# A change to a kernel

A Trainium2 kernel in raw Bass. Each change is traced through the code before it is run; then its result is given, and at the end why.

## The inputs

From the reference program:

~~~python
D_MODEL = 2048
BATCH = 1
SEQ = 256
DEPTH = 1
N_Q_HEADS = 16
N_KV_HEADS = 4
Q_GROUP = N_Q_HEADS // N_KV_HEADS
HEAD_DIM = 128
WINDOW = 128
BLOCK = 128
ATTN_WIDTH = N_Q_HEADS * HEAD_DIM
KV_WIDTH = N_KV_HEADS * HEAD_DIM
SSM_WIDTH = D_MODEL // 2
SSM_GROUP = 16
SSM_GROUPS = SSM_WIDTH // SSM_GROUP
SSM_STATE = 64
DT_MIN = 1e-3
DT_MAX = 1e-1
PEER_HEADS = 8
N_KEYS = 128
N_EXPERTS = N_KEYS * N_KEYS
PEER_QDIM = 256
PEER_HALF = PEER_QDIM // 2
PEER_TOPK = 16
PEER_TOKEN_BLOCK = 128
RMS_EPS = 1e-6
IN_WIDTH = ATTN_WIDTH + 2 * KV_WIDTH + SSM_WIDTH + 2 * D_MODEL
IN_SPLITS = (ATTN_WIDTH, ATTN_WIDTH + KV_WIDTH, ATTN_WIDTH + 2 * KV_WIDTH,
             ATTN_WIDTH + 2 * KV_WIDTH + SSM_WIDTH,
             ATTN_WIDTH + 2 * KV_WIDTH + SSM_WIDTH + D_MODEL)
MIX_WIDTH = D_MODEL
ATTN_WIDTH_2 = MIX_WIDTH // 2
REC_WIDTH = MIX_WIDTH - ATTN_WIDTH_2
N_ATTN_HEADS = 8
V_HEAD_DIM = ATTN_WIDTH_2 // N_ATTN_HEADS
QK_NOPE_DIM = 128
QK_ROPE_DIM = 64
Q_BLOCK = 128
def setup_inputs(seed=0):
    out = dict(first_inputs(seed))
    for name, value in second_inputs(seed + 1).items():
        if name != "x":
            out[name + "_2"] = value
    return out
def setup_inputs(seed=0):
    import zlib
    import numpy as np
    out = dict(_drawn_inputs(seed))
    spreads = {}
    factors = {'mix_norm_g': 3.569,
     'q_norm_g': 6.414,
     'k_norm_g': 6.442,
     'attn_sink': 3.943,
     'ssm_a_re': 64.0,
     'q_norm_g_2': 2.703,
     'k_head_norm_g_2': 2.68,
     'b_rgate_2': 6.192,
     'b_igate_2': 2.901,
     'ffn_norm_g_2': 7.547,
     'ssm_b_re': 2.902,
     'ssm_b_im': 2.893,
     'ssm_c_re': 2.805,
     'ssm_c_im': 2.923,
     'ffn_norm_g': 4.398,
     'conv_b_2': 3.257,
     'attn_out_norm_g_2': 2.903,
     'rec_out_norm_g_2': 2.909}
    for name, (base, spread) in spreads.items():
        noise = np.random.default_rng([zlib.crc32(name.encode()), seed]).standard_normal(out[name].shape)
        drawn = base * np.exp(spread * noise) if base else spread * noise
        out[name] = __import__('jax').numpy.asarray(drawn.astype(out[name].dtype))
    for name, factor in factors.items():
        out[name] = (out[name] * factor).astype(out[name].dtype)
    return out
~~~

## The kernel

This version passes the check below. Parts that the changes do not touch are left out, as marked.

~~~python
from contextlib import ExitStack
import numpy as np
import concourse.bass as bass
from concourse import mybir
F32 = mybir.dt.float32
I32 = mybir.dt.int32
U32 = mybir.dt.uint32
ALU = mybir.AluOpType
ACT = mybir.ActivationFunctionType
AX = mybir.AxisListType.X
ds = bass.ds
P = 128
T = 256
NT = T // P
D = 2048
KD = D // P
# ... lines 17 to 28 left out
NKEY, TOPK, PH = 128, 16, 8
UNITS = NT * PH
TOK_G = P // TOPK
GRP = P // TOK_G
RING = 8
GATHERS = 2 * UNITS * TOPK
DENSE = 32
# ... lines 36 to 51 left out
CHUNKS = 2 * PH
# ... lines 53 to 59 left out
QUERY_ORDER = [(0, 0), (1, 0)] + [(half, hd) for half in range(2) for hd in range(1, PH)]
# ... lines 61 to 69 left out
class Steps:
# ... lines 71 to 75 left out
        return self.n
    def wait(self, upto=None):
        upto = self.n if upto is None else upto
        if upto:
            self.eng.wait_ge(self.sem, upto)
    def link(self, ins):
        self.add(ins)
        self.wait()
    def clear(self):
# ... lines 85 to 94 stand in the diff
    u, g = divmod(n - 2, GRP)
    return 2 * u + g // 8 if u > 0 and g % 8 == 7 and 2 * u + g // 8 < UNITS else None
GATE_T = 8
GATE_N = P // GATE_T
GATE_AT = {101 + 2 * i: i for i in range(GATE_N)} | {136 + 2 * i: GATE_N + i for i in range(GATE_N)}
FIRST_UP = 169
NORM_2 = 269
def gate_batch_at(n):
    return GATE_AT.get(n)
def up_part_at(n):
    return min(max(n - FIRST_UP, 0) * 4 // 3, 4 * DENSE)
def two_blocks(nc, a, out):
    ctx = ExitStack()
    with ctx:
# ... lines 109 to 114 left out
        xs = sb("xs", NT * D)
        hs = sb("hs", NT * D)
        ht = sb("ht", KD * T)
        sc = sb("sc", 7168)
# ... lines 119 to 159 left out
        squares_ready = sem("squares_summed")
# ... lines 161 to 166 left out
        dve = sem("dve_steps")
# ... lines 168 to 221 left out
        stage_ready = sem("indices_ready")
        spread_ready = sem("indices_spread")
        turned = sem("indices_turned")
        stage_t_ready = sem("indices_by_row_ready")
        row_full = [sem(f"row_full{b}") for b in range(RING)]
        dots_done = sem("expert_dots")
        up_used = sem("up_rows_used")
        gelu_ready = sem("gelu_ready")
        wrep_ready = sem("weights_spread")
        v_done = sem("weights_turned")
# ... lines 232 to 238 left out
        du_evac = sem("dense_up_evacuated")
# ... lines 240 to 282 left out
        gain = sc[:, 0:D]
        def cut(base, sizes):
            at, res = base, []
# ... lines 286 to 324 left out
        key_n = big[:, 12288:14336].rearrange("p (h s c) -> p h s c", h=PH, s=2)
        kscore = wring[:, 8192:12288]
        dense_w = wring[:, 0:DENSE * T].rearrange("p (r n) -> p r n", r=DENSE)
        sdn = wring[:, 12288:16384].rearrange("p (b c) -> p b c", b=2)
        sup = wring[:, 12288:16384].rearrange("p (b r c) -> p b r c", b=2, r=4)
        hot_b = wring[:, 8192:8192 + GATE_T * P].rearrange("p (n c) -> p n c", n=GATE_T)
        gate_sb = wring[:, 9472:9984]
        hot_a = wring[:, 9216:9216 + GATE_T * DENSE].rearrange("p (n c) -> p n c", n=GATE_T)
        (rW2, rCA, rCB, rV, rIF, rTP, rPF, rIU, rPU, rP2, rIX, rIM, rGT, rSS, rAC, rGE, rWT, rWR, rDI2, rUI, rGM, rTM,
         rSL, rBL, rDO, rON, rTR, rCH, rRW, rRC, rHT, rKF, rKU, rFL) = cut(0, [256, 256, 256, 32, 32, 32, 32, 32, 16, 32, 16, 16, 32, 8, 32, 32, 16, 128, 256, 256,
                                  256, 768, 768, 1024, 2048, 128, 128, 1, 128, 4, DENSE, DENSE, DENSE, 16])
# ... lines 336 to 338 left out
        d_idx, u_idx, gate_m = usub(rDI2), usub(rUI), sub(rGM)
        tok_sel = sub(rTM).rearrange("p (t a n) -> p t a n", t=NT, a=3)
        selT = sub(rSL).rearrange("p (t a n) -> p t a n", t=NT, a=3)
        keyT = [w.rearrange("p (j c) -> p j c", j=PH) for w in (wring[:, 14336:15360], sub(rBL))]
        pqT = sub(rSL).rearrange("p (k n) -> p k n", k=3)
        w_blocks = sub(rBL).rearrange("p (b g c) -> p b g c", b=2, g=GRP)
# ... lines 345 to 347 left out
        score_of = kscore.rearrange("p (t h s c) -> p t h s c", t=NT, h=PH, s=2)
        first_scores = kscore.rearrange("p (t h s c) -> p t h s c", t=NT, h=PH, s=2)[:, :, :, 0, :]
        squares = wring[:, 12288:14336].rearrange("p (t h c) -> p t h c", t=NT, h=PH)
# ... lines 351 to 407 left out
        def _(sp):
# ... lines 409 to 442 left out
            def query_weights(r_pq, w):
                for i in range(CHUNKS):
# ... lines 445 to 447 left out
                    sp.dma_start(wslot[:, b, :], w[half * PH + hd]).then_inc(wfull[b], 16)
            query_weights(R_PQ, a["peer_w_query"])
            def dense_experts(layer, r_pq, down_t, up_t):
                sp.wait_ge(pop_dve, 5 * layer + 5)
                for r in range(DENSE):
                    b, n = r % 2, layer * DENSE + r
# ... lines 454 to 459 left out
                for m in range(DENSE):
                    b, n = m % 2, layer * DENSE + m
                    if m < 2:
                        sp.wait_ge(sdn_used, (layer + 1) * DENSE)
                    else:
                        sp.wait_ge(sup_used, n - 1)
                    for j in range(4):
                        c, r = divmod(4 * m + j, DENSE)
# ... lines 468 to 470 left out
                sp.wait_ge(sup_used, DENSE * (layer + 1))
# ... lines 472 to 499 left out
        def _(pool):
# ... lines 501 to 506 left out
            st.add(pool.affine_select(out=ident, in_=ident, compare_op=ALU.not_equal, fill=1.0, base=0,
                                      pattern=[[-1, P]], channel_multiplier=1))
            st.link(pool.iota(iota_t, pattern=[[1, T]], base=0, channel_multiplier=0,
# ... lines 510 to 530 left out
            st.link(pool.iota(dist, pattern=[[P, NT], [-1, T]], base=0, channel_multiplier=1,
                              allow_small_or_imprecise_dtypes=True))
            pool.sem_inc(dist_ready, 1)
            pool.wait_ge(dist_ready, 2)
            for sign in (1, -1):
                st.link(pool.affine_select(out=dist, in_=dist, compare_op=ALU.is_ge, fill=HUGE, base=WINDOW,
                                           pattern=[[-sign * P, NT], [sign, T]], channel_multiplier=-sign))
            pool.sem_inc(dist_ready, 1)
            def slot_free(layer, m):
                if m == 6:
                    pool.wait_ge(keys_evac, 4 * (layer + 1))
# ... lines 542 to 555 stand in the diff
                    out=gslot[:, m % RING, :], out_offset=None, in_=table[0],
                    in_offset=bass.IndirectOffsetOnAxis(ap=index, axis=0),
                    bounds_check=NKEY * NKEY - 1, oob_is_err=False).then_inc(row_full[m % RING], 16)
            def popularity_constants(layer):
                pool.wait_ge(h_ready, 2 * (layer + 1))
                st.add(pool.memset(ones_m, 1.0))
                st.add(pool.memset(below, 1.0))
                st.link(pool.iota(chan, pattern=[[0, 1]], base=0, channel_multiplier=1,
                                  allow_small_or_imprecise_dtypes=True))
                st.link(pool.affine_select(out=below, in_=below, compare_op=ALU.is_gt, fill=0.0, base=0,
                                           pattern=[[-1, P]], channel_multiplier=1))
# ... lines 567 to 584 stand in the diff
            for i in range(ROPE // 2):
                st.add(pool.memset(inv_freq[:, i:i + 1], float(
                    np.float32(ROPE_THETA) ** np.float32(-i / np.float32(ROPE // 2)))))
            st.wait()
            pool.sem_inc(consts_ready, 1)
            pool.wait_ge(c_msq, 2)
            st.link(pool.memset(causal, 0.0))
            for lo in (0, 2 * P):
                st.link(pool.affine_select(out=causal[:, lo:lo + P], in_=causal[:, lo:lo + P], compare_op=ALU.is_ge,
                                           fill=-HUGE, base=0, pattern=[[-1, P]], channel_multiplier=1))
# ... lines 595 to 598 left out
        def _(pe):
            def dense_slot(b, r, lhs, used, kt=KD, w_cols=512):
                g, per = b // 4, kt // KS
                if b % per == 0 and used is not None:
# ... lines 603 to 612 left out
            def dense_slot_T(b, r, rhs, used):
                g = b // 4
                if b % 4 == 0 and used is not None:
# ... lines 616 to 637 left out
            def scaled_tile(m, t, kk):
                n = batches[0]
                pe.wait_ge(diag_ready, 2 * m + t + 1)
                if n >= 2:
                    pe.wait_ge(tb_evac, n - 1)
                for j in range(4):
                    c = (kk * 4 + j) * P
                    mm = pe.matmul(tb[n % 2][:, j * P:(j + 1) * P], x[:, t, c:c + P], h[:, t, 0:P], start=True,
                                   stop=True)
                mm.then_inc(tb_filled, 1)
                batches[0] += 1
            def slots_by_tile(bs, r, lhs, used, kt, bank):
                pe.wait_ge(pair_evac[bank // 2], used)
                for t in range(NT):
                    for b in bs:
# ... lines 653 to 660 left out
                        elif t:
# ... lines 662 to 670 left out
            for kk in range(4):
                scaled_tile(0, 0, kk)
            scaled_tile(0, 1, 0)
            scaled_tile(0, 1, 1)
            for b in range(SLOTS):
# ... lines 676 to 678 left out
                if b < 2:
                    scaled_tile(0, 1, b + 2)
# ... lines 681 to 707 left out
            def ssm_tile(k):
                at = (0, 3, 5, 6, 7)
                slots = [divmod(7 * k + i, SLOTS) for i in range(7)]
# ... lines 711 to 827 left out
            def seven_products(n, aT):
                a_, b_, c_, d_ = dense_bank
                for name in RAW_ORDER[n]:
# ... lines 831 to 839 left out
                    elif name == "p2":
# ... lines 841 to 865 left out
            for kk in range(4):
                scaled_tile(1, 0, kk)
            def turn_keys(layer, n):
# ... lines 869 to 872 left out
                for j in range(4):
                    i = n * 4 + j
                    tr = pe.transpose(tb[n % 2][:, j * P:(j + 1) * P], key_n[:, i % PH, i // PH, :], ident)
# ... lines 876 to 886 left out
            def sum_squares(layer, part):
                pe.wait_ge(pop_dve, 5 * layer + part + 1)
                for t in range(NT):
                    for hd in range(4 * part, 4 * part + 4):
                        mm = pe.matmul(tb[0][:, 0:P], ones_m, squares[:, t, hd, :], start=(part == t == hd == 0),
                                       stop=(part == t == 1 and hd == PH - 1))
# ... lines 893 to 897 left out
            def list_product(layer):
                pe.wait_ge(pop_dve, 5 * layer + 4)
                pe.matmul(tb[1][:, P:P + DENSE], ones_m, sub(rHT), start=True, stop=True).then_inc(pop_pe, 1)
            def turn_early(n):
                pe.wait_ge(spread_ready, n + 1)
                pe.matmul(tb[0][:, 256:256 + GRP], sub(rCA)[:, 0:P], tok_div, start=True, stop=True).then_inc(turned, 1)
            def query_chunk(layer, r_pq, b_pq, i):
# ... lines 905 to 907 left out
                for part in range(4):
# ... lines 909 to 915 left out
                    if i == 0 and part < 2:
                        scaled_tile(2 * layer + 1, 1, part + 2)
                    elif i == 0:
# ... lines 919 to 921 left out
                    elif i == 1 and part < 2:
                        turn_keys(layer, part + 2)
                    elif part == (2 if i == 1 else 0):
                        key_scores(layer, b_pq, i - 1)
                    elif (i, part) == (6, 1):
# ... lines 927 to 929 left out
                    elif (i, part) == (9, 2):
                        sum_squares(layer, 1)
                    elif (i, part) == (10, 1):
                        turn_sums(layer)
                    elif (i, part) == (10, 3):
                        list_product(layer)
                    elif i in (12, 14) and part == 2:
                        turn_early(layer * UNITS + i // 2 - 6)
            def peer_scores(layer, r_pq, b_pq):
                scaled_tile(2 * layer + 1, 1, 0)
                scaled_tile(2 * layer + 1, 1, 1)
# ... lines 941 to 944 left out
            def down_quarter(layer, i):
                r, part = divmod(i, 4)
                bank = dense_out[r // 2 % 2]
                if part == 0:
                    pe.wait_ge(sdn_full[r % 2], 16 * (layer * (DENSE // 2) + r // 2 + 1))
                    if r % 2 == 0 and r >= 4:
                        pe.wait_ge(dd_evac, layer * (DENSE // 2) + r // 2 - 1)
                for k in range(4 * part, 4 * part + 4):
                    mm = pe.matmul(bank[:, (r % 2) * T:(r % 2 + 1) * T], sdn[:, r % 2, k * P:(k + 1) * P], hT[:, k, :],
                                   start=(k == 0), stop=(k == KD - 1), skip_group_check=True)
                if part == 3:
                    mm.then_inc(sdn_used, 1)
            def up_part(layer, i):
                c, r = divmod(i, DENSE)
                m = i // 4
                if i == 0:
                    pe.wait_ge(dd_evac, (layer + 1) * (DENSE // 2))
                    pe.wait_ge(gate_evac, (layer + 1) * GRP)
                if r == 0 and c:
                    pe.wait_ge(du_evac, 8 * layer + 2 * c)
                if r % 4 == 0:
                    pe.wait_ge(sup_full[m % 2], 64 * (layer * (DENSE // 2) + m // 2 + 1))
                for t in range(NT):
                    mm = pe.matmul(dense_out[t][:, :], dense_w[:, r, t * P:(t + 1) * P], sup[:, m % 2, r % 4, :],
                                   start=(r == 0), stop=(r == DENSE - 1))
                if r % 4 == 3:
                    mm.then_inc(sup_used, 1)
            def turn_indices(n):
                pe.wait_ge(spread_ready, n + 1)
                pe.matmul(turn_bank[:, 0:GRP], sub(rCA)[:, 0:P], tok_div, start=True, stop=True).then_inc(turned, 1)
            def turn_weights(n):
                pe.wait_ge(wrep_ready, n + 1)
                pe.matmul(turn_bank[:, GRP:2 * GRP], sub(rWR), tok_div, start=True, stop=True).then_inc(v_done, 1)
            def turn_selections(layer, t):
                pe.wait_ge(stage_t_ready, layer * UNITS + (t + 1) * PH)
                if t:
                    pe.wait_ge(gate_evac, layer * GRP + GRP // 2)
                for j in range(3):
                    tr = pe.transpose(gate_bank[:, j * P:(j + 1) * P], tok_sel[:, t, j, :], ident)
                tr.then_inc(sel_done, 1)
            def dense_gates(layer, hb):
                n, bank = layer * NT * GATE_N + hb, dense_out[hb // 2 % 2]
                pe.wait_ge(hot_ready, 2 * n + 2)
                if hb == 0:
                    pe.wait_ge(dd_evac, (layer + 1) * (DENSE // 2))
                if hb % GATE_N == 0:
                    pe.wait_ge(sel_ready, 2 * (layer * NT + hb // GATE_N + 1))
                if hb % 2 == 0 and n >= 4:
                    pe.wait_ge(gate_copied, n // 2 - 1)
                for j in range(GATE_T):
                    q, col = j % 4, (hb % 2 * 2 + j // 4) * P
                    mm = pe.matmul(bank[32 * q:32 * q + 32, col:col + P], hot_a[:, j, :], hot_b[:, j, :], start=True,
                                   stop=True, skip_group_check=True)
                mm.then_inc(hot_mm, 1)
            def turn_gates(layer, b):
                n = layer * GRP + b
                pe.wait_ge(gate_copied, n + 1)
                if n:
                    pe.wait_ge(gate_evac, n)
                for j in range(4):
                    tr = pe.transpose(gate_bank[:, j * P:(j + 1) * P], gate_sb[:, j * P:(j + 1) * P], ident)
                tr.then_inc(gate_done, 1)
            def row_sums(layer, u, g):
                m, j = up_place(u, g), g // 4
                if g == 0:
                    pe.wait_ge(stat_ready, layer * UNITS + u + 1)
                if u == PH and g % 4 == 0:
                    pe.wait_ge(acc_used, 32 * layer + 4 * (j + 1))
                pe.wait_ge(row_full[m % RING], 16 * (layer * (GATHERS // RING) + m // RING + 1))
                for q in range(4):
                    mm = pe.matmul(acc_bank[j][32 * q:32 * q + 32, :], w_blocks[:, u % 2, g, :],
                                   gslot[:, m % RING, q * 512:(q + 1) * 512], start=(u % PH == 0 and g % 4 == 0),
                                   stop=(u % PH == PH - 1 and g % 4 == 3), skip_group_check=True)
                mm.then_inc(up_used, 1)
            def expert_products(layer):
                base = layer * UNITS
# ... lines 1021 to 1050 stand in the diff
                pe.wait_ge(gates_loaded, 32)
                pe.wait_ge(xc_ready, 1)
                for hh in range(NH2):
                    if hh >= 2:
                        pe.wait_ge(gate_act, 2 * (hh - 1))
                    for g in range(2):
                        mm = pe.matmul(mb[hh % 2][:, g * T:(g + 1) * T], w_gates[:, g, hh, :], xcT[:, hh, :],
                                       start=(g == 0), stop=True, skip_group_check=True)
                    mm.then_inc(gate_mm, 1)
# ... lines 1060 to 1074 left out
            for kk in range(4):
                scaled_tile(2, 1, kk)
# ... lines 1077 to 1162 left out
            for c in range(4):
                for s in slots_by_tile(range(2 * c, 2 * c + 2), R_WO2 + 1, hT, 2 * B_WO2 + 4 + (c // 2) * 2, 8,
                                       2 * (c % 2)):
                    if c == 3 and s == 0:
                        for kk in range(4):
                            scaled_tile(3, 0, kk)
# ... lines 1169 to 1171 left out
        def _(act):
            st = Steps(act, acs)
            batches = [0]
            def norm_rms(m):
                for t in range(NT):
# ... lines 1177 to 1179 left out
                    else:
                        act.wait_ge(squares_ready, 2 * m + t + (m == 0))
                    act.activation(stat[:, 4 + t:5 + t], stat[:, t:t + 1], ACT.Sqrt, scale=1.0 / D,
# ... lines 1183 to 1233 left out
            def ssm_tile(k):
                done_after = {0: 1, 1: 3, 2: 3, 3: 5, 4: 5, 5: 7, 6: 7}
                ends = [divmod(7 * k + i, SLOTS) + (done_after[i],) for i in range(7) if (7 * k + i) % 4 == 3]
# ... lines 1237 to 1239 left out
                for s in range(8):
# ... lines 1241 to 1243 left out
                    if k * 8 + s + 1 < 8 * SSM_K:
                        raw_phase(*divmod(k * 8 + s + 1, 8))
# ... lines 1246 to 1262 left out
            def gate_sigmoid(col):
                for t in range(NT):
                    act.activation(proj[:, t, col:col + D], proj[:, t, col:col + D], ACT.Sigmoid).then_inc(gate_sig, 1)
# ... lines 1266 to 1317 left out
            def peer_head(layer, g, keys, r_pq):
# ... lines 1319 to 1326 left out
                for i in range(CHUNKS):
# ... lines 1328 to 1337 left out
                    if i in (3, 13):
                        peer_soft(layer * UNITS + i // 8, i // 8)
            def dense_gelu(layer, p):
                act.wait_ge(sdn_used, layer * DENSE + 2 * p + 2)
                act.activation(dense_w[:, 2 * p:2 * p + 2, :].rearrange("p r n -> p (r n)"), dense_out[p % 2][:, :],
                               ACT.Gelu).then_inc(dd_evac, 1)
            def second_one_hots(layer, hb):
                n = layer * NT * GATE_N + hb
                t, c = hb // GATE_N, hb % GATE_N * GATE_T
                if hb % GATE_N == 0:
# ... lines 1348 to 1350 left out
                i2, gate, minus = ([row[:, c + i:c + i + 1] for i in range(GATE_T)]
                                   for row in (selT[:, t, 1], selT[:, t, 2], tok_sel[:, t, 0]))
                for i in range(GATE_T):
                    ins = act.activation(hot_b[:, i, :], iota_t[:, 0:P], ACT.Abs, scale=-1.0, bias=i2[i])
                st.link(ins)
                for i in range(GATE_T):
                    ins = act.activation(hot_b[:, i, :], hot_b[:, i, :], ACT.Relu, scale=minus[i], bias=gate[i])
                ins.then_inc(hot_ready, 1)
            def copy_gates(layer, b):
                n = layer * GRP + b
# ... lines 1361 to 1364 left out
            def row_gelu(n, b):
                act.wait_ge(dots_done, (n + 1) * TOPK)
                act.activation(sub(rGE)[:, b * TOPK:(b + 1) * TOPK], sub(rAC)[:, b * TOPK:(b + 1) * TOPK],
                               ACT.Gelu).then_inc(gelu_ready, 1)
            def peer_units(layer):
                base = layer * UNITS
                for u in range(UNITS):
                    for k in range(TOPK):
                        n, ahead = u * TOPK + k, 2 * u + k // 8
                        if k % 8 == 4 and u and ahead < UNITS:
                            peer_soft(base + ahead, ahead % 2)
                        for p in range(max(quarter_at(n - 2), 0) // 8, max(quarter_at(n - 1), 0) // 8):
                            dense_gelu(layer, p)
                        if gate_batch_at(n) is not None and gate_batch_at(n) % 2:
                            copy_gates(layer, gate_batch_at(n) // 2)
                        if gate_batch_at(n + 1) is not None:
                            second_one_hots(layer, gate_batch_at(n + 1))
# ... lines 1382 to 1503 left out
        def _(v):
# ... lines 1505 to 1515 left out
            def squares_of(t, lo, hi):
                return v.tensor_tensor_reduce(h[:, t, lo:hi], x[:, t, lo:hi], x[:, t, lo:hi], 1.0, 0.0, ALU.mult, ALU.add,
                                              stat[:, t:t + 1])
# ... lines 1519 to 1522 left out
            def row_scales(m, t):
                v.wait_ge(rms_ready, 2 * m + t + 1)
                st.link(v.reciprocal(stat[:, 6 + t:7 + t], stat[:, 4 + t:5 + t]))
                v.tensor_scalar(h[:, t, 0:P], ident, stat[:, 6 + t:7 + t], None, ALU.mult).then_inc(diag_ready, 1)
            def take_tile(m, t, which=range(4)):
                for kk in which:
                    n, col = batches[0], 16 * m + 4 * kk
                    v.wait_ge(tb_filled, n + 1)
                    v.tensor_tensor(hT[:, kk * 4:(kk + 1) * 4, t * P:(t + 1) * P],
                                    tb[n % 2][:, :].rearrange("p (k n) -> p k n", k=4),
                                    gain_cols[:, col:col + 4].unsqueeze(2).broadcast_to([P, 4, P]),
                                    ALU.mult).then_inc(tb_evac, 1)
                    batches[0] += 1
# ... lines 1536 to 1543 left out
            squares_of(0, 0, D).then_inc(squares_ready, 1)
# ... lines 1545 to 1676 left out
            def attention_head(j, g, r, used):
# ... lines 1678 to 1726 left out
                st.clear()
# ... lines 1728 to 1783 left out
            for n in range(2):
# ... lines 1785 to 1805 left out
                st.clear()
            def output_round(n):
# ... lines 1808 to 1813 left out
                if n == 3:
                    st.link(squares_of(0, 0, 1536))
                    st.link(v.tensor_scalar(stat[:, 8:9], stat[:, 0:1], 1.0 / D, EPS, ALU.mult, ALU.add))
                sums_u_and_v(n)
                st.link(v.tensor_tensor(xc[0][1], xc[0][1], diff_v, ALU.add))
                if n == 3:
                    squares_of(0, 1536, D).then_inc(squares_ready, 1)
                st.add(v.tensor_tensor(xc[1][1], xc[1][1], diff_v, ALU.add))
                st.link(v.tensor_tensor(xc[1][0], xc[1][0], first_u, ALU.add))
                if n == 3:
                    st.link(v.tensor_tensor_reduce(h[:, 0, 1024:D], x[:, 1, 0:1024], x[:, 1, 0:1024], 1.0, 0.0,
                                                   ALU.mult, ALU.add, stat[:, 1:2]))
                    st.link(v.tensor_scalar(stat[:, 9:10], stat[:, 1:2], 1.0 / D, EPS, ALU.mult, ALU.add))
                    row_scales(1, 0)
# ... lines 1828 to 1833 left out
            squares_of(1, 1024, D).then_inc(squares_ready, 1)
            batches[0] += 8
            take_tile(1, 0, (0, 1))
            row_scales(1, 1)
            take_tile(1, 0, (2, 3))
            take_tile(1, 1)
            for t in range(NT):
                normed(0, t)
            def second_pieces_and_norm():
# ... lines 1843 to 1846 left out
                for t in range(NT):
                    second_piece(3, t)
                    squares_of(t, 1536, D).then_inc(squares_ready, 1)
                    row_scales(3, t)
                    take_tile(3, t)
                    normed(1, t)
            def choose_keys(layer, u, s):
                val, iu = sub(rV), usub(rIU)
                src, alt = kscore[:, u * 256 + s * P:u * 256 + (s + 1) * P], sub(rW2)[:, s * P:(s + 1) * P]
                c = 16 * s
                if u < PH:
                    v.wait_ge(sk_evac, CHUNKS * layer + QUERY_ORDER.index((s, u)) + 1)
                st.link(v.max(val[:, c:c + 8], src))
                st.add(v.max_index(iu[:, c:c + 8], val[:, c:c + 8], src))
                st.link(v.match_replace(alt, val[:, c:c + 8], src, -HUGE))
                st.link(v.max(val[:, c + 8:c + 16], alt))
                st.link(v.max_index(iu[:, c + 8:c + 16], val[:, c + 8:c + 16], alt))
# ... lines 1864 to 1870 left out
            def rank_keys(layer):
# ... lines 1872 to 1881 left out
                v.tensor_scalar(sub(rHT), iota_t[:, 0:DENSE], rank, chan, ALU.is_equal, ALU.mult).then_inc(pop_dve, 1)
            def list_keys(layer):
                v.wait_ge(pop_pe, 3 * layer + 3)
                st.add(v.tensor_copy(dense_keys, tb[1][:, P:P + DENSE]))
                st.link(v.tensor_copy(dense_u, tb[1][:, P:P + DENSE]))
                v.sem_inc(pop_dve, 1)
            def choose_pairs(u):
                val, cand = sub(rV), sub(rCA)
                b = u % 2
                c3 = cand.rearrange("p (a b) -> p a b", a=TOPK)
                st.link(v.tensor_tensor(c3, val[:, 0:16].unsqueeze(2).broadcast_to([P, 16, 16]),
                                        val[:, 16:32].unsqueeze(1).broadcast_to([P, 16, 16]), ALU.add))
                top = sub(rTP)[:, b * TOPK:(b + 1) * TOPK]
                pos = usub(rPU)
                st.link(v.max(top[:, 0:8], cand))
                st.add(v.max_index(pos[:, 0:8], top[:, 0:8], cand))
                st.link(v.match_replace(sub(rCB), top[:, 0:8], cand, -HUGE))
                st.link(v.max(top[:, 8:16], sub(rCB)))
                v.tensor_scalar(sub(rSS)[:, b:b + 1], top[:, 0:1], -1.0, None, ALU.mult).then_inc(topk_v, 1)
                st.link(v.max_index(pos[:, 8:16], top[:, 8:16], sub(rCB)))
            def decode_rows(unit, u):
                b, t, hd = u % 2, u // PH, u % PH
# ... lines 1904 to 1920 left out
                if u == 0:
                    v.tensor_copy(d_idx[:, mine], sub(rIX)).then_inc(stage_ready, 1)
            def decode_gates(unit, u):
                b, t, hd = u % 2, u // PH, u % PH
# ... lines 1925 to 1927 left out
                st.link(v.tensor_tensor(match, tok_sel[:, t, 0, cols].unsqueeze(2).broadcast_to([P, TOPK, DENSE]),
                                        dense_keys.unsqueeze(1).broadcast_to([P, TOPK, DENSE]), ALU.is_equal))
                st.link(v.tensor_reduce(sub(rFL), match, AX, ALU.max))
                st.link(v.scalar_tensor_tensor(sub(rIM), sub(rFL), float(SKIP), sub(rIX), ALU.mult, ALU.add))
                if u:
                    v.tensor_copy(d_idx[:, mine], sub(rIM)).then_inc(stage_ready, 1)
# ... lines 1934 to 1944 left out
            def decode(unit, u):
                decode_rows(unit, u)
                decode_gates(unit, u)
            def collect(unit, u):
                v.wait_ge(turned, unit + 1)
                rows = tb[0][:, 256:256 + GRP] if u < 2 else turn_bank[:, 0:GRP]
                v.tensor_copy(u_idx[:, u * GRP:(u + 1) * GRP], rows).then_inc(stage_t_ready, 1)
            def row_dot(layer, u, k):
                m, n = down_place(u, k), (layer * UNITS + u) * TOPK + k
                if n:
                    v.wait_ge(dots_done, n)
                v.wait_ge(row_full[m % RING], 16 * (layer * (GATHERS // RING) + m // RING + 1))
                i = u % 2 * TOPK + k
                v.tensor_tensor_reduce(dot_out, gslot[:, m % RING, :], h[:, u // PH, :], 1.0, 0.0, ALU.mult, ALU.add,
                                       sub(rAC)[:, i:i + 1]).then_inc(dots_done, 1)
            def spread_weights(n, u):
                b = u % 2
                v.wait_ge(gelu_ready, n + 1)
                st.link(v.tensor_tensor(sub(rWT), gate_m[:, u * TOPK:(u + 1) * TOPK],
                                        sub(rGE)[:, b * TOPK:(b + 1) * TOPK], ALU.mult))
                v.tensor_tensor(sub(rWR).rearrange("p (i k) -> p i k", i=TOK_G),
                                sub(rWT).unsqueeze(1).broadcast_to([P, TOK_G, TOPK]),
                                tok_mod.unsqueeze(2).broadcast_to([P, TOK_G, TOPK]),
                                ALU.mult).then_inc(wrep_ready, 1)
            def weight_blocks(n, u):
                if n >= 2:
                    v.wait_ge(up_used, (n - 1) * GRP)
                v.wait_ge(v_done, n + 1)
                v.tensor_tensor(
                    w_blocks[:, u % 2].rearrange("p (q r) c -> p q r c", q=4),
                    turn_bank[:, GRP:2 * GRP].rearrange("p (q r) -> p q r", q=4).unsqueeze(3)
                    .broadcast_to([P, 4, 4, 32]),
                    col_mask.unsqueeze(1).broadcast_to([P, 4, 4, 32]), ALU.mult).then_inc(stat_ready, 1)
            def add_row_sums(layer, t, j):
                rows = slice(32 * j, 32 * j + 32)
                v.wait_ge(up_used, (layer * UNITS + t * PH + PH - 1) * GRP + 4 * j + 4)
                for q in range(4):
                    xc = x[rows, t, q * 512:(q + 1) * 512]
                    v.tensor_tensor(xc, acc_bank[j][32 * q:32 * q + 32, :], xc, ALU.add).then_inc(acc_used, 1)
                v.wait_ge(acc_used, 4 * (layer * 8 + t * 4 + j + 1))
                v.sem_inc(x_rows, 4)
            def add_dense(layer, c):
                v.wait_ge(sup_used, layer * DENSE + (c + 1) * (DENSE // 4))
                for t in range(NT):
                    xc = x[:, t, c * 512:(c + 1) * 512]
                    v.tensor_tensor(xc, dense_out[t][:, :], xc, ALU.add).then_inc(du_evac, 1)
                v.wait_ge(du_evac, 8 * layer + 2 * c + 2)
                v.sem_inc(x_dense, 2)
            def take_selections(layer, t):
                v.wait_ge(sel_done, layer * NT + t + 1)
                v.tensor_scalar(tok_sel[:, t, 0, :], gate_bank[:, 2 * P:3 * P], -1.0, None, ALU.mult).then_inc(sel_ready, 1)
                v.tensor_copy(selT[:, t].rearrange("p a n -> p (a n)"), gate_bank[:, 0:3 * P]).then_inc(sel_ready, 1)
            def first_one_hots(layer, hb):
                n = layer * NT * GATE_N + hb
                t, c = hb // GATE_N, hb % GATE_N * GATE_T
                if hb % GATE_N == 0:
                    v.wait_ge(sel_ready, 2 * (layer * NT + t + 1))
                if n:
                    v.wait_ge(hot_mm, n)
                v.tensor_tensor(hot_a, selT[:, t, 0, c:c + GATE_T].unsqueeze(2).broadcast_to([P, GATE_T, DENSE]),
                                dense_keys.unsqueeze(1).broadcast_to([P, GATE_T, DENSE]),
                                ALU.is_equal).then_inc(hot_ready, 1)
            def take_gates(layer, b):
                v.wait_ge(gate_done, layer * GRP + b + 1)
                if b == 0:
                    v.wait_ge(dd_evac, (layer + 1) * (DENSE // 2))
                w = dense_w[:, :, b * 16:(b + 1) * 16]
                v.tensor_tensor(w, gate_bank[:, 0:16 * DENSE].rearrange("p (n r) -> p r n", r=DENSE), w,
                                ALU.mult).then_inc(gate_evac, 1)
            def peer_units(layer):
                base = layer * UNITS
# ... lines 2016 to 2018 left out
                for s in range(2):
                    choose_keys(layer, 0, s)
                choose_pairs(0)
                decode_rows(base, 0)
                square_scores(layer, 0)
                for k in range(EARLY_DOTS):
                    row_dot(layer, 0, k)
                square_scores(layer, 1)
                rank_keys(layer)
                row_dot(layer, 0, EARLY_DOTS)
                list_keys(layer)
                decode_gates(base, 0)
                for s in range(2):
                    choose_keys(layer, 1, s)
                collect(base, 0)
                choose_pairs(1)
# ... lines 2035 to 2082 stand in the diff
            v.sem_inc(x_ready, 16)
            squares_of(1, 0, D).then_inc(squares_ready, 1)
            row_scales(2, 1)
            take_tile(2, 1)
            v.wait_ge(rope_loaded, 16 * 5)
            v.wait_ge(consts_ready, 2)
            st.link(v.tensor_copy(pos_f, pos_i))
            a0, a1, n0 = ang[:, 0], ang[:, 1], rnd[:, 0]
            for t in range(NT):
# ... lines 2092 to 2248 left out
            st.clear()
            with v.Fori(0, NH2 // 2) as i2:
# ... lines 2251 to 2270 left out
                st.clear()
# ... lines 2272 to 2281 left out
def kernel(**inputs):
# ... lines 2283 to 2286 left out
    for tail, down, up in (("", "peer_down", "peer_up"), ("_2", "peer_u_2", "peer_v_2")):
        d, u = given[down][0], given[up][0]
        given["dense_down" + tail] = np.ascontiguousarray(
            d.reshape(NKEY, NKEY, KD, P).transpose(0, 3, 2, 1)).reshape(NKEY, P, D)
        given["dense_up" + tail] = np.ascontiguousarray(u.reshape(NKEY, NKEY, 4, 512).transpose(2, 0, 1, 3))
    for name in ("peer_w_query", "peer_w_q_2"):
        given[name] = np.ascontiguousarray(
            given[name][0].reshape(KD, P, PH, 2, P).transpose(3, 2, 1, 0, 4)).reshape(CHUNKS, P, D)
# ... lines 2295 to 2298 left out
    y = nc.dram_tensor("out0", (1, T, D), F32, kind="ExternalOutput").ap()
# ... lines 2300 to 2303 left out
~~~

## The check

Each version is built for the chip and then run in the instruction-level simulator with its race detector on. The run must end, and the outputs must be finite and agree with the reference within bounds. A version can fail by a data race, a semaphore race, a deadlock, NaN or inf, wrong values, a read of memory that it has not written, or a refusal by the build. The simulator fills memory that was never written with NaN and refuses most reads of bytes that still belong to an earlier tile.

## Change 1, to the kernel above

~~~diff
--- before.py
+++ after.py
@@ -85,10 +85,15 @@
         self.wait()
         self.eng.sem_clear(self.sem)
         self.n = 0
+LAG = 3
+FIRST_DOWN = TOPK + LAG
+STEPS = UNITS * TOPK + FIRST_DOWN
 def down_place(u, k):
-    return TOPK + (u - 1) * 2 * TOPK + 2 * k + 1 if u else k
+    i = u * TOPK + k
+    return i if i < FIRST_DOWN else 2 * i + 1 - FIRST_DOWN
 def up_place(u, g):
-    return TOPK + u * 2 * TOPK + 2 * g if u < UNITS - 1 else GATHERS - TOPK + g
+    i = u * GRP + g
+    return min(FIRST_DOWN + 2 * i, GATHERS // 2 + i)
 def quarter_at(n):
     return min(4 + max(n - TOPK, 0) * 3 // 2, 4 * DENSE)
 def turned_at(n):
@@ -542,14 +547,14 @@
                 m -= RING
                 if m < 0:
                     return
-                if m < TOPK:
+                if m < FIRST_DOWN:
                     pool.wait_ge(dots_done, layer * UNITS * TOPK + m + 1)
-                elif m >= GATHERS - TOPK:
-                    pool.wait_ge(up_used, layer * UNITS * GRP + m - (GATHERS - TOPK) + (UNITS - 1) * GRP + 1)
-                elif (m - TOPK) % 2 == 0:
-                    pool.wait_ge(up_used, layer * UNITS * GRP + (m - TOPK) // 2 + 1)
+                elif m >= GATHERS - FIRST_DOWN:
+                    pool.wait_ge(up_used, layer * UNITS * GRP + m - GATHERS // 2 + 1)
+                elif (m - FIRST_DOWN) % 2 == 0:
+                    pool.wait_ge(up_used, layer * UNITS * GRP + (m - FIRST_DOWN) // 2 + 1)
                 else:
-                    pool.wait_ge(dots_done, layer * UNITS * TOPK + TOPK + (m - TOPK) // 2 + 1)
+                    pool.wait_ge(dots_done, layer * UNITS * TOPK + FIRST_DOWN + (m - FIRST_DOWN) // 2 + 1)
             def fetch(layer, m, table, index):
                 slot_free(layer, m)
                 pool.indirect_dma_start(
@@ -567,18 +572,18 @@
                 pool.sem_inc(pop_const, 1)
             def gathers(layer, down, up):
                 base = layer * UNITS
-                for u in range(UNITS + 1):
-                    for k in range(TOPK):
-                        if u:
-                            if k == 0:
-                                pool.wait_ge(stage_t_ready, base + u)
-                            i = (u - 1) * GRP + k
-                            fetch(layer, up_place(u - 1, k), up, u_idx[:, i:i + 1])
-                        if u < UNITS:
-                            if k == 0:
-                                pool.wait_ge(stage_ready, base + u + 1)
-                            i = u * TOPK + k
-                            fetch(layer, down_place(u, k), down, d_idx[:, i:i + 1])
+                for n in range(STEPS):
+                    i = n - FIRST_DOWN
+                    if i >= 0:
+                        u, g = divmod(i, GRP)
+                        if g == 0:
+                            pool.wait_ge(stage_t_ready, base + u + 1)
+                        fetch(layer, up_place(u, g), up, u_idx[:, i:i + 1])
+                    u, k = divmod(n, TOPK)
+                    if u < UNITS:
+                        if k == 0:
+                            pool.wait_ge(stage_ready, base + u + 1)
+                        fetch(layer, down_place(u, k), down, d_idx[:, n:n + 1])
             popularity_constants(0)
             gathers(0, a["peer_down"], a["peer_up"])
             pool.wait_ge(x_ready, 16)
@@ -1021,30 +1026,29 @@
                 pe.wait_ge(stage_t_ready, base + 2)
                 for i in range(quarter_at(0)):
                     down_quarter(layer, i)
-                for u in range(UNITS + 1):
-                    for g in range(GRP):
-                        n = u * GRP + g
-                        if u and g == 0:
-                            turn_weights(base + u - 1)
-                        if gate_batch_at(n - 1) is not None and gate_batch_at(n - 1) % 2:
-                            turn_gates(layer, gate_batch_at(n - 1) // 2)
-                        if gate_batch_at(n) is not None:
-                            dense_gates(layer, gate_batch_at(n))
-                        if turned_at(n) is not None:
-                            turn_indices(base + turned_at(n))
-                        if n in (84, 134):
-                            turn_selections(layer, int(n == 134))
-                        if u:
-                            row_sums(layer, u - 1, g)
-                        for i in range(quarter_at(n), quarter_at(n + 1)):
-                            down_quarter(layer, i)
-                        for i in range(up_part_at(n), up_part_at(n + 1)):
-                            up_part(layer, i)
-                        if layer == 0 and n in (NORM_2, NORM_2 + 1):
-                            if n == NORM_2:
-                                pe.wait_ge(du_evac, 8)
-                            scaled_tile(2, 0, 2 * (n - NORM_2))
-                            scaled_tile(2, 0, 2 * (n - NORM_2) + 1)
+                for n in range(STEPS):
+                    u, g = divmod(n - FIRST_DOWN, GRP)
+                    if g == GRP - 2 and u + 1 < UNITS:
+                        turn_weights(base + u + 1)
+                    if gate_batch_at(n - 1) is not None and gate_batch_at(n - 1) % 2:
+                        turn_gates(layer, gate_batch_at(n - 1) // 2)
+                    if gate_batch_at(n) is not None:
+                        dense_gates(layer, gate_batch_at(n))
+                    if turned_at(n) is not None:
+                        turn_indices(base + turned_at(n))
+                    if n in (84, 134):
+                        turn_selections(layer, int(n == 134))
+                    if u >= 0:
+                        row_sums(layer, u, g)
+                    for i in range(quarter_at(n), quarter_at(n + 1)):
+                        down_quarter(layer, i)
+                    for i in range(up_part_at(n), up_part_at(n + 1)):
+                        up_part(layer, i)
+                    if layer == 0 and n in (NORM_2, NORM_2 + 1):
+                        if n == NORM_2:
+                            pe.wait_ge(du_evac, 8)
+                        scaled_tile(2, 0, 2 * (n - NORM_2))
+                        scaled_tile(2, 0, 2 * (n - NORM_2) + 1)
             peer_scores(0, R_PQ, B_PQ)
             expert_products(0)
             def lru_gates():
@@ -2035,48 +2039,48 @@
                 decode(base + 1, 1)
                 for k in range(EARLY_DOTS + 1, TOPK):
                     row_dot(layer, 0, k)
-                for u in range(UNITS + 1):
-                    for k in range(TOPK):
-                        n = u * TOPK + k
-                        if 0 < u < UNITS:
-                            row_dot(layer, u, k)
-                        if u and k == 0:
-                            weight_blocks(base + u - 1, u - 1)
-                        ahead, part = 2 * u + k // 8, k % 8
-                        if n == 4:
-                            collect(base + 1, 1)
-                        if part == 4 and 3 <= ahead <= UNITS:
-                            collect(base + ahead - 1, ahead - 1)
-                        if u and ahead < UNITS:
-                            if part in (0, 2):
-                                choose_keys(layer, ahead, part // 2)
-                            elif part == 4:
-                                choose_pairs(ahead)
-                            elif part == 6:
-                                decode(base + ahead, ahead)
-                        if n in (85, 135):
-                            take_selections(layer, int(n == 135))
-                        hb = gate_batch_at(n - 2)
-                        if hb is not None and hb % (16 // GATE_T) == 16 // GATE_T - 1:
-                            take_gates(layer, hb // (16 // GATE_T))
-                        if gate_batch_at(n + 1) is not None:
-                            first_one_hots(layer, gate_batch_at(n + 1))
-                        if u in (PH, UNITS) and k % 4 == 0 and k:
-                            add_row_sums(layer, u // PH - 1, k // 4 - 1)
-                        if u == PH + 1 and k == 0:
-                            add_row_sums(layer, 0, 3)
-                        for c in range(4):
-                            if up_part_at(n - 1) < DENSE * (c + 1) <= up_part_at(n):
-                                add_dense(layer, c)
-                        if layer == 0 and n == NORM_2 - 1:
-                            squares_of(0, 0, D).then_inc(squares_ready, 1)
-                            row_scales(2, 0)
-                        elif layer == 0 and n == NORM_2 + 1:
-                            take_tile(2, 0)
-                    if u < UNITS:
-                        spread_weights(base + u, u)
-                    st.clear()
+                for n in range(STEPS):
+                    u, k = divmod(n, TOPK)
+                    if 0 < u < UNITS:
+                        row_dot(layer, u, k)
+                    if 0 < u <= UNITS and k == 0:
+                        spread_weights(base + u - 1, u - 1)
+                    if 0 < u <= UNITS and k == LAG - 1:
+                        weight_blocks(base + u - 1, u - 1)
+                    ahead, part = 2 * u + k // 8, k % 8
+                    if n == 4:
+                        collect(base + 1, 1)
+                    if part == 4 and 3 <= ahead <= UNITS:
+                        collect(base + ahead - 1, ahead - 1)
+                    if u and ahead < UNITS:
+                        if part in (0, 2):
+                            choose_keys(layer, ahead, part // 2)
+                        elif part == 4:
+                            choose_pairs(ahead)
+                        elif part == 6:
+                            decode(base + ahead, ahead)
+                    if n in (85, 135):
+                        take_selections(layer, int(n == 135))
+                    hb = gate_batch_at(n - 2)
+                    if hb is not None and hb % (16 // GATE_T) == 16 // GATE_T - 1:
+                        take_gates(layer, hb // (16 // GATE_T))
+                    if gate_batch_at(n + 1) is not None:
+                        first_one_hots(layer, gate_batch_at(n + 1))
+                    t, late = divmod(n - FIRST_DOWN - (PH - 1) * TOPK, PH * TOPK)
+                    if t >= 0 and late in (4, 8, 12, 16):
+                        add_row_sums(layer, t, late // 4 - 1)
+                    for c in range(4):
+                        if up_part_at(n - 1) < DENSE * (c + 1) <= up_part_at(n):
+                            add_dense(layer, c)
+                    if layer == 0 and n == NORM_2 - 1:
+                        squares_of(0, 0, D).then_inc(squares_ready, 1)
+                        row_scales(2, 0)
+                    elif layer == 0 and n == NORM_2 + 1:
+                        take_tile(2, 0)
+                    if k == TOPK - 1:
+                        st.clear()
                 add_row_sums(layer, 1, 3)
+                st.clear()
                 v.wait_ge(x_rows, 32 * (layer + 1))
                 v.wait_ge(x_dense, 8 * (layer + 1))
             peer_units(0)
~~~

### Trace

1. The diff, hunk by hunk.
- New `LAG = 3`, `FIRST_DOWN` = 19 and `STEPS` = 275. `down_place` and `up_place` are rewritten, which moves the `gslot` ring slots.
- `slot_free` has new thresholds on `dots_done` and `up_used`.
- `gathers` becomes a flat loop. Up rows trail down rows by 19 steps, with waits on `stage_ready` and `stage_t_ready`.
- PE `expert_products`: `turn_weights` moves to g == 14 of the preceding unit (`turn_bank`, `v_done`), and `row_sums` runs at n-19. `turned_at` is unchanged.
- Vector `peer_units`: `spread_weights` is at k == 0 and `weight_blocks` at k == 2. `add_row_sums` moves (`acc_bank`), and so do the `st.clear` calls.

2. Places. UNITS = 16, GRP = 128 // 8 = 16, GATHERS = 512. Down i < 19 gives 0..18, i = 19 gives 20, and i = 255 gives 492. Up i = 0 gives 19, i = 236 gives 491, i = 237 gives min(493, 493), and i = 255 gives 511. Together they cover 0..511 once each. The Pool order is up then down: n = 19 issues 19, 20; n = 255 issues 491, 492; n = 256 issues 493. The order is ascending, so `16 * (layer * 64 + m // RING + 1)` counts correctly.

3. Does `slot_free` name the right reader? After m -= 8, m = 18 waits for 19 dots and m = 19 waits for `up_used` 1. m = 20 waits for 19 + 0 + 1 = 20 dots, m = 492 waits for 19 + 236 + 1 = 256 dots, and m = 493 waits for `up_used` 238. Each is the exact reader of that place.

4. Can Pool starve?
- `stage_ready` for unit a is needed at n = 16a. The Vector engine decodes a at 8a+6 for a ≥ 2, for example 22 against 32.
- `stage_t_ready` for unit u is needed at 19+16u. `collect(u)` runs at 8(u+1)+4 for u ≥ 2, 28 against 51, and units 0 and 1 are collected by n = 4.
- In the middle of the loop the down gather of step n waits for dot n-4, and the up gather waits for sum i-4. No wait reaches forward.

5. Weights chain. On PE, n = 17 gives `divmod(-2, 16)` = (-1, 14), so `turn_weights(base + 0)` runs. n = 33 gives unit 1, and n = 257 gives unit 15. At n = 273 the guard `u + 1 < UNITS` stops it. The Vector engine spreads unit 0 at 16, 1 at 32 and 15 at 256, and builds blocks at 18, 34 and 258. PE first needs `stat_ready` at 19, 35 and 259. The rows PE needs to reach 33 are up i ≤ 13, which Pool fetches by step 32 with dots no later than 28. No cycle forms.

6. Is `w_blocks[:, u % 2]` overwritten while in use? `v.wait_ge(up_used, (n - 1) * GRP)` requires unit n-2 complete. For `rWR`, `spread_weights(u)` follows `weight_blocks(u-1)`, which waited for `v_done`. `rGE` and `rAC` halves alternate: `spread_weights(u-2)` at step 16(u-1) waited for `gelu_ready` before the dots of u rewrite its half. These hold.

7. Accumulator evacuation. For t = 0, late = 4, 8, 12, 16 falls at n = 135, 139, 143, 147. The first wait needs sum i = 115, which PE issues at 134. PE's first `acc_used` wait is i = 128 at n = 147, after Vector step 135. For t = 1 the steps are 263, 267 and 271, and j = 3 follows the loop. The norm at 268 reads x tile 0, whose sums and dense parts (last at 265) are done.

8. `st.clear` runs at k == 15, last at n = 271, and once more after the loop. It waits on its own count first. `wait` skips a zero count. No other engine is seen waiting on that semaphore.

9. The gate batches keep their steps. Batch 31 is at n = 166, `turn_gates` at 167, `take_gates` at 168, and the first up part at 169. PE needs 16 `gate_evac` there and has them. ACT's loop is unchanged.

10. `turn_bank` now. It carries two column ranges: `turn_indices` writes `turn_bank[:, 0:GRP]` and `turn_weights` writes `turn_bank[:, GRP:2 * GRP]`. The Vector engine reads them in `collect` and `weight_blocks`. Together they span 128 bytes, so one bank is the natural reading; the allocation line is left out. The Trainium skill's PSUM page requires two engines to be kept apart per bank and quadrant, not per address, and says the hardware does not arbitrate.

11. Index turns against `collect`. `turn_indices(4)` at PE 41 waits `spread_ready` 5, which should come from the decode at Vector step 38, after `collect(3)` at 36. The increment itself is left out. `turn_weights(1)` at PE 33 waits `wrep_ready` 2 from Vector step 32, after `collect(2)` at 28. Both are ordered.

12. Index turns against `weight_blocks`. `turned_at(25)` = 2, and PE has by then passed `row_sums(0, 0)` at 19, which waited for `stat_ready` 1. That closes the first trip. `turned_at(33)`: n-2 = 31, divmod = (1, 15), 15 % 8 == 7, so unit 3. The same PE step 33 issues `turn_weights(base + 1)` first. Its `v_done` 2 releases `weight_blocks(1)`, which reads columns 16..31. PE then goes to `turn_indices(base + 3)`, whose only wait is `spread_ready` 4, met around Vector step 30. No wait on `stat_ready` 2 comes until `row_sums(1, 0)` at n = 35.

13. Does any other edge order that pair? The `row_sums` after it, at n = 33, is i = 14, u = 0, g = 14, and tests `stat_ready` only at g == 0. `gate_batch_at(33)` is None. On the Vector side, `weight_blocks(1)` waits for `v_done` 2 alone, since n = 1 skips `up_used`; `turned` 4 is waited for only at step 36. So the PE write of columns 0..15 and the Vector read of columns 16..31 are unordered in either direction.

14. Was it ordered before? The old `turn_weights(1)` stood at n = 32, and `row_sums(1, 0)` in that same step waited for `stat_ready` 2 before n = 33 turned indices. The lag removed that separation. The pattern repeats at n = 49, 65, 81, 97, 113 and 129, in both layers.

15. How likely is an overlap in time? Two long `row_dot` calls, 33 and 34, lie between the spread and the read, so a prompt PE finishes first. A late PE can overlap. The bytes are disjoint, so the finding rests on the checker treating the bank as the unit of conflict by ordering rather than by clock.

16. Weighing. Ring places, slot waits, the weights chain and evacuation all close, and no deadlock or wrong value was found. The one fault is the unordered use of `turn_bank` at PE step 33. The forecast is a PSUM bank conflict reported as a race, with a pass remaining possible if only bytes or actual timing count.

Verdict before the run: it fails with a data race (chance of passing: 40 in 100).

### Result

The version failed with a data race.

~~~text
RaceCondition: Single-core race (core 0)
READ(sc) without proper synchronization with prior op WRITE(sc) which is DVE instruction #1389, but this READ is only synchronized with DVE instructions through #1385.
Prior Instruction I-22852 : DVE TensorTensor wait:S[dve_steps]>=1 out=[dt.float32@sc_set+1128:[[7168, 128], [1, 128]]] in=[dt.float32@sc_set+1112:[[7168, 128], [0, 8], [1, 16]], dt.float32@cn_set+752:[[976, 128], [1, 8], [0, 16]]] op=AluOpType.mult  update:S[weights_spread]++1
Current Instruction I-12084 :  PE Matmult wait:S[weights_spread]>=0 out=[dt.float32@bank6_set+16:[[512, 128], [1, 16]]] in=[dt.float32@cn_set+760:[[976, 128], [1, 16]], dt.float32@sc_set+1128:[[7168, 128], [1, 128]]] start_tensor_calc=True stop_tensor_calc=True tile_size=(128, 128) tile_position=(0, 0)  update:S[weights_turned]++1
~~~

## Trying a fix

The WRITE in the message is DVE's spread of 128 columns at `sc_set+1128`, which increments `weights_spread`. The READ is a PE matmul of those columns into `bank6_set+16`; it waits for `weights_spread` at 0, so it is `turn_weights(-1)`. The changed loop calls it at n = 1: `divmod(1 - 19, 16)` is (-2, 14), and `u + 1 < UNITS` admits -1. Trace step 5 began at n = 17. The stray call also increments `v_done`, releasing every `weight_blocks` one unit early; layer 1 repeats it at n = 1. The guard needs a lower bound; the other shifted loops have one. Steps 12 to 14 hold separately: the lag also left `turn_indices` unordered against `weight_blocks` in `turn_bank`. A `stat_ready` wait restores that order and the bank rule of the Trainium skill's PSUM page.

~~~diff
--- before.py
+++ after.py
@@ -1029,5 +1029,5 @@
                 for n in range(STEPS):
                     u, g = divmod(n - FIRST_DOWN, GRP)
-                    if g == GRP - 2 and u + 1 < UNITS:
+                    if g == GRP - 2 and 0 <= u + 1 < UNITS:
                         turn_weights(base + u + 1)
                     if gate_batch_at(n - 1) is not None and gate_batch_at(n - 1) % 2:
@@ -1036,4 +1036,5 @@
                         dense_gates(layer, gate_batch_at(n))
                     if turned_at(n) is not None:
+                        pe.wait_ge(stat_ready, base + (turned_at(n) + 1) // 2)
                         turn_indices(base + turned_at(n))
                     if n in (84, 134):
~~~

With the bound, `turn_weights` runs for units 0 to 15 only, at n = 17 to 257, and `v_done` counts once per unit. The new wait asks for `stat_ready` 2 at PE step 33; Vector supplies it at step 34 from the turn PE has already issued, and its dots need at most `up_used` 12 of the 14 issued before. No cycle is found at 49 to 129 either. The left-out lines remain the main risk. Chance of passing: 83 in 100.

The patched version passed the check.

The run confirms that the patched version passes the simulator; it was not run on a chip. The bound cures the reported read. The `stat_ready` wait orders `turn_bank`, but no run tested it alone, and it holds PE at step 33 until Vector has reached step 34, and likewise at 49 to 129. "releasing every `weight_blocks` one unit early" is false in layer 1: the lead is two. "Steps 12 to 14 hold" overlooks that `v_done` was already 2 after n = 17.

## Why change 1 failed

The old guard `if u and g == 0` ran on u from 0 upward, so no call named a unit below the layer's first. The lagged quotient starts at -2.

In layer 0 the stray call's wait, `pe.wait_ge(wrep_ready, n + 1)`, asks for nothing. In layer 1 it asks for a count already met, and turns whatever `rWR` then holds; the lines between the layers are not all printed.

The deciding rule comes from the message and the code: a read and a write of the same bytes on two engines need an order, and the stray read has no wait that covers the write. Where every increment is of 1, as those of `v_done` are, a wait for at least a count also proves its event only if an increment that it does not count is ordered after the wait, or after the increments that it counts. The stray increment comes before those. The bound restores both, as `v_done` again rises once per unit.

A chip is exposed too, because engines synchronise only through semaphores. A late PE would let stale weights into `w_blocks`, with no error unless its write and Vector's read meet in the bank at the same time. No chip run shows this.

The bank hazard has its own rule: PE and Vector are kept apart per bank and quadrant. Before the change, the `stat_ready` wait in the `row_sums` of the step that turned the weights kept it.

The trace in hindsight. The forecast of a data race came true, but by a wrong cause. Step 5 decided it: it tried n = 17, 33, 257 and 273, and skipped n = 1, where g is also 14.

Step 6, "which waited for `v_done`. ... These hold": `v_done` is one ahead after PE step 1, so that wait does not prove the matching turn.

Step 12, "Its `v_done` 2 releases `weight_blocks(1)`": the stray turn and the turn of unit 0 at n = 17 have already brought `v_done` to 2 in layer 0, so that wait can pass before `turn_weights(base + 1)` runs.

Step 16, "The one fault is the unordered use of `turn_bank` at PE step 33": the stray turn at step 1 is another, and the one reported. Its claim that the weights chain closes is false for the same reason.

The step 33 hazard is real by the printed order but is not named by the message. The patched version closes it together with the stray call, so the runs do not show whether the check would have reported it. Step 8 rested on left-out lines, as did parts of 10 and 11.

To carry over. When nested loops are flattened into a lagged `divmod(n - offset, size)`, run every n below the offset: negative quotients still give remainders that can match a one-sided guard, and a stray call shifts the later counts of any semaphore that it raises.
